# A change to a kernel

A Trainium2 kernel in raw Bass. Each change is traced through the code before it is run; then its result is given, and at the end why.

## The inputs

From the reference program:

~~~python
D_MODEL = 1024
BATCH = 1
SEQ = 256
DEPTH = 2
CHUNK = 64
Q_BLOCK = 128
NORM_EPS = 1e-6
POOL_WIDTH = D_MODEL // 4
POOL_GROUPS = 4
POOL_GROUP_DIM = POOL_WIDTH // POOL_GROUPS
POOL_WINDOWS = (2, 4, 8, 16)
CONV_WIDTH = D_MODEL // 4
CONV_K = 3
SGU_WIDTH = D_MODEL // 4
SGU_GROUPS = 4
SGU_GROUP_DIM = SGU_WIDTH // SGU_GROUPS
SGU_SEG = 128
DIFF_HEADS = 4
DIFF_QK_DIM = 64
DIFF_V_DIM = 2 * DIFF_QK_DIM
ATTN_WIDTH = DIFF_HEADS * DIFF_V_DIM
REL_BUCKETS = 32
REL_MAX_DIST = 128
N_SOFTMAX_MAPS = 2 * DIFF_HEADS
N_BRANCH = 4
D_FF = 2816
N_EXPERTS = 8
TOP_K = 2
D_FF_EXPERT = 3584
N_DENSE = (DEPTH + 1) // 2
N_MOE = DEPTH // 2
OFF_POOL = 0
OFF_CONV = OFF_POOL + POOL_WIDTH
OFF_SGU = OFF_CONV + 3 * CONV_WIDTH
OFF_ATTN = OFF_SGU + 2 * SGU_WIDTH
OFF_GATE = OFF_ATTN + 3 * ATTN_WIDTH
IN_COLS = OFF_GATE + N_BRANCH * D_MODEL
N_MEM = 256
GROUP_WIDTH = 512
D_MIX = 4 * GROUP_WIDTH
RET_HEADS = 4
RET_HEAD_DIM = 128
RET_CHUNK = 128
ROPE_BASE = 10000.0
SSD_HEADS = 8
def setup_inputs(seed=0):
    out = dict(first_inputs(seed))
    for name, value in second_inputs(seed + 1).items():
        if name != "x":
            out[name + "_2"] = value
    return out
def setup_inputs(seed=0):
    import zlib
    import numpy as np
    out = dict(_drawn_inputs(seed))
    spreads = {}
    factors = {'sgu_ln_g': 3.755,
     'k_norm_g': 2.695,
     'post_norm_g_2': 3.976,
     'conv_b_2': 3.446,
     'd_skip_2': 8.0,
     'ssd_norm_g_2': 5.257,
     'mem_norm_g_2': 8.0}
    for name, (base, spread) in spreads.items():
        noise = np.random.default_rng([zlib.crc32(name.encode()), seed]).standard_normal(out[name].shape)
        drawn = base * np.exp(spread * noise) if base else spread * noise
        out[name] = jnp.asarray(drawn.astype(out[name].dtype))
    for name, factor in factors.items():
        out[name] = (out[name] * factor).astype(out[name].dtype)
    return out
~~~

## The kernel

This version passes the check below. Parts that the changes do not touch are left out, as marked.

~~~python
import math
from contextlib import ExitStack
import numpy as np
import concourse.bass as bass
from concourse import mybir
F32 = mybir.dt.float32
U32 = mybir.dt.uint32
I32 = mybir.dt.int32
F32R = mybir.dt.float32r
ALU = mybir.AluOpType
ACT = mybir.ActivationFunctionType
AX = mybir.AxisListType
P = 128
SEQ, D = 256, 1024
TB = SEQ // P
KC = D // P
# ... lines 17 to 26 left out
D_FF, EXPERTS, D_EXP = 2816, 8, 3584
FF_PAIRS = [(j * WIDE, min(WIDE, D_FF - j * WIDE)) for j in range(-(-D_FF // WIDE))]
FF_BOTH = ("FG", len(FF_PAIRS) - 1)
EX_PAIRS = D_EXP // WIDE
# ... lines 31 to 42 left out
CAPACITY = 96
GROUP = 32
TRIPLE = CAPACITY // GROUP
QUADS = P // GROUP
UNITS_OF = (WIDE, 384)
Q_D = D // QUADS
ROUNDS_F = EXPERTS * -(-(SEQ - CAPACITY) // P)
DVE_E = 2
F_CREDIT = 6
NSLOT = 5
# ... lines 53 to 55 left out
NBANK = 8
TILE = 4096
NHIGH = 3
# ... lines 59 to 98 left out
class Ring:
    def __init__(self, n, credit=0):
        self.n, self.used, self.place, self.credit, self.next = n, [0] * n, {}, credit, 0
        self.told, self.telling = [0] * n, {}
    def lay(self, names, trips=1, kept=(), silent=(), offsets=None):
        order, held, s = [], set(), self.next
        if offsets is not None:
            order = [(s + k) % self.n for k in offsets]
            s = (order[-1] + 1) % self.n
        for name in names[len(order):]:
            while s in held:
                s = (s + 1) % self.n
            order.append(s)
            if name[:2] in kept or name[0] in kept:
                held.add(s)
            s = (s + 1) % self.n
        self.next = s
        seen = [0] * self.n
        for name, s in zip(names, order):
            assert name not in self.place, name
            self.place[name] = (s, self.used[s] + seen[s], order.count(s))
            seen[s] += 1
        self.used = [u + trips * p for u, p in zip(self.used, seen)]
        loud = [(name, s) for name, s in zip(names, order) if name not in silent]
        seen = [0] * self.n
        for name, s in loud:
            self.telling[name] = (self.told[s] + seen[s], sum(s == z for _, z in loud))
            seen[s] += 1
        self.told = [u + trips * p for u, p in zip(self.told, seen)]
    def slot(self, name):
        return self.place[name][0]
    def before(self, name, i=None):
# ... lines 131 to 137 left out
class Turns:
    def __init__(self, n, names, trips, credit):
        self.n, self.credit, self.per = n, credit, len(names)
        self.at = {name: k for k, name in enumerate(names)}
        self.used = [len(range(s, trips * self.per, n)) for s in range(n)]
    def turn(self, name, e):
        return e * self.per + self.at[name]
# ... lines 145 to 161 left out
def expert_tiles(r):
# ... lines 163 to 167 left out
    for j in range(EX_PAIRS):
        w += [("EG", r, j), ("EU", r, j)]
    return w + [("ED", r, k) for k in range(EX_CH // 4)]
def expert_slots():
    count = 3 * EX_PAIRS
    assert count % NSLOT == 1 and count // NSLOT == NSLOT - 1
    out, turn = [], 0
    for k in range(count):
        if k and k % (NSLOT - 1) == 0:
            out.append(NSLOT - 1)
        else:
            out.append(turn)
# ... lines 180 to 186 stand in the diff
def attention_step(step):
    out = []
# ... lines 189 to 220 left out
def ffn_jobs():
# ... lines 222 to 228 left out
    j += [("FD", n, b) for n in range(2) for b in range(TB)]
    j += [("FT", len(FF_PAIRS) - 1, b) for b in range(TB)]
# ... lines 231 to 241 stand in the diff
    j += [("Y", r, 0), ("Y", r, 1), ("ET", r, EX_PAIRS - 1)]
    return j
# ... lines 244 to 296 left out
    if kind in ("EG", "EU") and tile[1] == "m":
# ... lines 298 to 305 left out
        return ("M", *tile[1:], 1)
# ... lines 307 to 311 left out
def kernel_program(nc, t):
    token_tiles = expert_tiles("m")
    tiles, banks = Turns(NSLOT, token_tiles, EXPERTS, F_CREDIT), Ring(NBANK)
    raws, tops = Ring(NRAW), Ring(NTOP)
    raws.lay(DENSE)
    tops.lay(TOPS)
# ... lines 318 to 325 left out
    for l in range(LAYERS):
        banks.lay(first_jobs(l), silent=silent)
# ... lines 328 to 333 stand in the diff
    banks.lay(SECOND_JOBS, LAYERS, kept=("OY",), silent=silent)
    tiles_f, banks_f = Ring(NSLOT, F_CREDIT), Ring(NBANK, F_CREDIT)
    tiles_f.lay(expert_tiles("f"), ROUNDS_F, offsets=expert_slots())
    banks_f.lay(expert_jobs("f"), ROUNDS_F, kept=("Y",), silent=silent)
    banks_f.lay([("SF", b, n) for b in range(TB) for n in range(2)])
    ctx = ExitStack()
    with ctx:
        def sb(name, shape, dt=F32):
            return ctx.enter_context(nc.sbuf_tensor(name, shape, dt))
        def sem(name):
            return ctx.enter_context(nc.semaphore(name))
# ... lines 345 to 347 left out
        def rounded(name, shape, at):
            return nc.alloc_sbuf_tensor_at(name, [P, *shape], F32R, offset=at)
# ... lines 350 to 355 left out
        xs, xs_at = placed("xs", [P, TB, D])
# ... lines 357 to 363 left out
        ident, flip, ge, lt, le, ones, slots_row = (consts[:, k, :] for k in range(7))
# ... lines 365 to 367 left out
        ARENA = 25344
        arena, arena_at = placed("arena", [P, ARENA])
# ... lines 370 to 384 left out
        def shaped(v, *shape):
            if len(shape) == 1:
                return v
            names = "abcd"[:len(shape)]
            return v.rearrange(f"p ({' '.join(names)}) -> p {' '.join(names)}",
                               **{k: s for k, s in zip(names[1:], shape[1:])})
# ... lines 391 to 401 left out
        def under(v, n):
            return v.unsqueeze(1).to_broadcast([v.shape[0], n, *v.shape[1:]])
# ... lines 404 to 472 left out
        E = Views()
        w_low = rounded("w_low", [NSLOT, TILE], ring_at)
        w_high = rounded("w_high", [NHIGH, TILE], arena_at + 4 * E.at)
        M = Views(TILE)
# ... lines 477 to 480 left out
        last_kept = arena[:, kept_at:M.at]
        assert M.at <= NHIGH * TILE
        E(NHIGH, TILE)
# ... lines 484 to 489 left out
        mg0_high[0] = rounded("mg0_high_a", [KC // 2, SEQ], arena_at + 4 * E.at)
        hid_e = E(2, WIDE)
# ... lines 492 to 497 stand in the diff
        y_rows = E(D)
        ye_low = rounded("ye_low", [2, WIDE], arena_at + 4 * E.at)
        x_rows = E(D)
# ... lines 501 to 504 left out
        xg = shaped(flat(xT)[:, 0:KC * P], KC, P)
        y_out = shaped(y_rows[:, 0:TRIPLE * Q_D], TRIPLE, Q_D)
        early = Views(NHIGH * TILE)
        mgk_high = rounded("mgk_high", [KC, SEQ], arena_at + 4 * early.at)
        early(KC, SEQ)
        memT_first = early(KC // 2, SEQ)
        early = Views(NHIGH * TILE + TILE + P)
# ... lines 512 to 522 stand in the diff
        mask_strict, mask_incl = C(TRI), C(TRI)
        rope_c, rope_s = C(TB, P), C(TB, P)
        decay = C(4, TRI)
        par = C(96)
        C.line_up()
        post_row = C(D)
# ... lines 529 to 573 left out
        yo = shaped(flat(xz), TB, D)
# ... lines 575 to 577 left out
        hn_dram = nc.dram_tensor("normalised_rows", [SEQ, D], F32, kind="Internal")
        km_dram = nc.dram_tensor("memory_keys", [P, 4 * SEQ], F32, kind="Internal")
        kept_dram = nc.dram_tensor("last_rows", [P, M.at - kept_at], F32, kind="Internal")
        y_dram = nc.dram_tensor("expert_rows", [EXPERTS - 1, CAPACITY, D], F32, kind="Internal")
        raw_full = [sem(f"raw_full{k}") for k in range(NRAW)]
        raw_free = [sem(f"raw_free{k}") for k in range(NRAW)]
# ... lines 584 to 590 stand in the diff
        bank_free = [sem(f"bank_free{k}") for k in range(NBANK)]
        f_tile_full = [sem(f"f_tile_full{k}") for k in range(NSLOT)]
        f_tile_free = [sem(f"f_tile_free{k}") for k in range(NSLOT)]
# ... lines 594 to 608 left out
        hn_y_out, index_ready, rows_fetched = sem("hn_y_out"), sem("index_ready"), sem("rows_fetched")
        sel_ready, f_sel_ready, moe_done, f_done = sem("sel_ready"), sem("f_sel_ready"), sem("moe_done"), sem("f_done")
# ... lines 611 to 630 left out
        x1_in_out_done, asked = sem("x1_in_out_done"), sem("asked")
        def full(job, i=None):
            if job in closes:
                return tile_used(closes[job], i)
            if closing_half(job, i) is not None:
                return raw_used(closing_half(job, i))
            r, s = (banks_f, f_bank_full) if job in banks_f.place else (banks, bank_full)
            return s[r.slot(job)], r.completed(job, i)
# ... lines 639 to 657 left out
        def drained(job, i=None):
            r, s = (banks_f, f_bank_free) if job in banks_f.place else (banks, bank_free)
            return s[r.slot(job)], r.freed(job, i) + 1
# ... lines 661 to 669 left out
        def out_of(job):
            r = banks_f if job in banks_f.place else banks
            return bank[r.slot(job)]
        def head_turn(l, n, b):
            return at(l, 4, (2 * n + b if l == 0 else 2 * b + n) + 1)
        def at(i, per, n):
            return n if i is None else i * per + n
        EX_TILES = 3 * EX_PAIRS
        EG, EU, ED = (lambda p: 2 * p), (lambda p: 2 * p + 1), (lambda k: 2 * EX_PAIRS + k)
# ... lines 679 to 686 left out
        class Steps:
            def __init__(self, eng, s):
                self.eng, self.s, self.n, self.i, self.per = eng, s, 0, None, 0
            def link(self, ins):
                ins.then_inc(self.s, 1)
                self.n += 1
                self.eng.wait_ge(self.s, self.n if self.i is None else self.n + self.i * self.per)
# ... lines 694 to 754 left out
        def _(sp):
            def load(name, e):
                k, n, pieces = sources(name, e)
# ... lines 758 to 762 left out
            def load_further(name, e, i):
                k, n, pieces = sources(name, e)
                s = tiles_f.slot(name)
                sp.wait_ge(f_tile_free[s], tiles_f.freed(name, i))
                sp.sem_inc(asked, 1)
# ... lines 768 to 820 left out
            pieces = [(0, 0, D), (1, 0, WIDE), (1, WIDE, D)]
# ... lines 822 to 826 left out
        def _(pe):
# ... lines 828 to 860 left out
            def weigh(tile, jobs, i=None, x=(xT_high, xT_low), first=True, last=True, outs=None, in_turn=False,
# ... lines 862 to 866 left out
                steps = [(h, [job]) for job in jobs for h in parts] if in_turn else [(h, jobs) for h in parts]
# ... lines 868 to 916 left out
            def turn(job, src, i=None, order=ident):
                o = begin(job, i)
                for k, v in enumerate(src):
                    mm = pe.transpose(o[:, k * P:(k + 1) * P], v, order)
                mm.then_inc(*end(job, i))
# ... lines 922 to 1016 left out
            def mixer(l):
# ... lines 1018 to 1024 left out
                else:
                    pe.wait_ge(*drained(("X", "1", l, 0, 1)))
# ... lines 1027 to 1029 left out
                    pe.wait_ge(*drained(("X", "1", l, 1, 1)))
# ... lines 1031 to 1094 left out
                pe.wait_ge(*drained(("X", "M", l, 0, 1)))
# ... lines 1096 to 1098 left out
                pe.wait_ge(*drained(("X", "M", l, 1, 1)))
# ... lines 1100 to 1105 left out
                pe.wait_ge(*drained(("X", "2", l, 0, 1)))
            def ffn():
# ... lines 1108 to 1115 left out
                pe.wait_ge(*drained(("X", "2", 0, 1, 1)))
# ... lines 1117 to 1141 left out
            def gather(jobs, ready, i=None):
                pe.wait_ge(*ready)
                for hf, job in enumerate(jobs):
                    o = begin(job, i)
                    for k in range(4):
                        c = 4 * hf + k
                        for b in range(TB):
                            mm = pe.matmul(o[:, k * P:(k + 1) * P], xs[:, b, c * P:(c + 1) * P], sel[:, b, :],
                                           start=b == 0, stop=b == TB - 1)
                    mm.then_inc(*end(job, i))
# ... lines 1152 to 1158 left out
            def token_experts(meanwhile):
# ... lines 1160 to 1189 left out
                def down(k, e, o):
# ... lines 1191 to 1193 left out
                    for c in range(4):
                        n = 4 * k + c
                        half = n >= HALF // P
                        b = GROUP * (n - half * HALF // P)
                        for i in range(TRIPLE):
                            for q in range(QUADS):
                                mm = pe.matmul(o[i // 2][GROUP * q:GROUP * (q + 1), Q_D * (i % 2):Q_D * (i % 2 + 1)],
                                               hidT_m[half][:, i, b:b + GROUP],
                                               w[:, c, Q_D * q:Q_D * (q + 1)], start=n == 0 and i != 1,
                                               stop=n == EX_CH - 1 and i != 0)
                            if n == EX_CH - 1 and i == 1:
# ... lines 1205 to 1219 stand in the diff
                    up("EG", 1, e, next_tokens)
                    up("EU", 1, e)
# ... lines 1222 to 1238 stand in the diff
                for e in range(EXPERTS):
                    expert(e, e < EXPERTS - 1)
                return more
            def experts(r, sel_sem):
                def expert(e, follows):
# ... lines 1244 to 1262 left out
                    def turn_hidden(p):
                        pe.wait_ge(*drained(("EU", r, p), e))
# ... lines 1265 to 1276 left out
                    for k in range(EX_PAIRS):
                        pe.wait_ge(*drained(("ET", r, k), e))
                        if k == EX_PAIRS - 1 and follows:
                            pe.wait_ge(*drained(("GX", r, 1), e + 1))
# ... lines 1281 to 1300 left out
                        if k == 3 and follows:
                            gather([("GX", r, 0), ("GX", r, 1)], (sel_sem, e + 2), e + 1)
                gather([("GX", r, 0), ("GX", r, 1)], (sel_sem, 1), 0)
                pe.wait_ge(*drained(("GX", r, 1), 0))
# ... lines 1305 to 1323 left out
            for s in range(NSLOT):
                pe.sem_inc(tile_free[s], F_CREDIT)
# ... lines 1326 to 1357 left out
            pe.wait_ge(*drained(("X", "2", 1, 1, 1)))
# ... lines 1359 to 1584 left out
            with nc.body("tensor_overflow", parent=home):
# ... lines 1586 to 1588 left out
                for s in range(NSLOT):
                    pe.sem_inc(f_tile_free[s], F_CREDIT)
                for s in range(NBANK):
                    pe.sem_inc(f_bank_free[s], F_CREDIT)
# ... lines 1593 to 1600 left out
        def _(pool):
# ... lines 1602 to 1641 left out
            pool.dma_start(brev, bass.AP(bias_dram, 0, [[1, P], [REL, MAPS], [1, SEQ]])).then_inc(brev_in, 16)
# ... lines 1643 to 1656 left out
            for l in range(LAYERS):
# ... lines 1658 to 1660 left out
                if l == 0:
                    pool.wait_ge(*full(("X", "M", 0, 1, 1)))
                    pool.dma_start(norm1_row, t["norm1_g"][1].partition_broadcast(P)).then_inc(norm1_row_in[1], 16)
            pool.wait_ge(*full(("M", 1, 1, 1, 1)))
            pool.dma_start(memS, t["mem_2"][0].rearrange("(b p) d -> p b d", p=P)).then_inc(mem_in, 16)
            pool.wait_ge(hn_y_out, 32)
# ... lines 1667 to 1682 stand in the diff
            for l in range(LAYERS):
                pool.wait_ge(mg_ready, KC + KC // 2 if l == 0 else 3 * KC)
                pool.dma_start(pre_rows[l], t["pre_norm_g_2"][l].partition_broadcast(P)).then_inc(row_in, 16)
                if l == 0:
                    pool.wait_ge(*full("MV1", 0))
                    pool.dma_start(arena[:, 0:2816], t["second_constants"]).then_inc(maps_in, 16)
# ... lines 1689 to 1695 left out
        def _(act):
            steps = Steps(act, act_step)
# ... lines 1698 to 1702 left out
            def inv_root(out, ss, n, signal=None, more=EPS):
# ... lines 1704 to 1707 left out
                else:
                    ins.then_inc(signal, 1)
# ... lines 1710 to 1713 left out
            def high(tag, l, b, some=range(2)):
                for hf in some:
                    job = ("X", tag, l, b, hf)
                    act.wait_ge(*full(job))
                    act.activation(xT_high[:, 4 * hf:4 * hf + 4, b * P:(b + 1) * P], shaped(out_of(job)[:, :], 4, P),
                                   ACT.Copy).then_inc(xt_in, 1)
# ... lines 1720 to 1730 left out
            def split(tile, some=None):
                for h in halves(tile) if some is None else some:
# ... lines 1733 to 1739 left out
                    elif tops.before(half) > 0:
                        act.wait_ge(top_free[tops.slot(half)], tops.before(half))
                        act.wait_ge(raw_low_in, split_at[TOPS[TOPS.index(half) - NTOP]] + 1)
                    act.activation(top_view(half), raw_view(half), ACT.Copy).then_inc(top_in, 1)
            def attention(kind, l, u):
# ... lines 1745 to 1756 left out
                elif kind == "AT":
# ... lines 1758 to 1760 left out
                    act.activation(flat(mixT[:, u % 2])[:, 0:n], out_of(("AT", l, u))[:, 0:n],
                                   ACT.Copy).then_inc(*fr(("AT", l, u)))
                elif kind == "PV":
                    qb, hd = UNITS[u]
                    act.wait_ge(*full(("PV", l, u)))
                    act.activation(o_t[:, qb, hd * P:(hd + 1) * P], out_of(("PV", l, u))[:, 0:P],
                                   ACT.Copy).then_inc(*fr(("PV", l, u)))
# ... lines 1768 to 1775 left out
            def mixer(l):
                if l == 0:
# ... lines 1778 to 1780 left out
                    act.wait_ge(*full(("X", "1", l, 0, 0)))
                    act.activation(x_first, shaped(out_of(("X", "1", l, 0, 0))[:, :], 4, P),
                                   ACT.Copy).then_inc(x_piece_router_high, 1)
# ... lines 1784 to 1786 left out
                    act.activation(first_top[:, 0:2, :], first[:, 0:2, :], ACT.Copy).then_inc(x_piece_router_high, 1)
                    high("1", l, 0, (1,))
                    act.wait_ge(raw_full[raws.slot(DENSE[0])], 16)
                    act.activation(first_top[:, 2:4, :], first[:, 2:4, :], ACT.Copy).then_inc(top_in, 1)
# ... lines 1791 to 1954 left out
            def turned(p):
                k = FF_PAIRS[p][1] // P
                for b in range(TB):
                    job = ("FT", p, b)
                    act.wait_ge(*full(job))
                    act.activation(hidT_high[:, 4 * p:4 * p + k, b * P:(b + 1) * P],
                                   shaped(out_of(job)[:, 0:k * P], k, P), ACT.Copy).then_inc(silu_hidT_in, 1)
            def mem_turned(b):
                for hf in range(2):
                    job = ("X", "E", b, hf)
                    act.wait_ge(*full(job))
                    act.activation((memT_first, memT[1])[hf][:, :, b * P:(b + 1) * P], shaped(out_of(job)[:, :], 4, P),
                                   ACT.Copy).then_inc(*fr(job))
            def output_high(r, e):
                for n in range(2):
                    act.wait_ge(*full(("Y", r, n), e))
                    act.activation(ye_high[:, n, :], out_of(("Y", r, n))[:, :], ACT.Copy).then_inc(ye_high_in[r], 1)
            def last_rows():
                for n in range(2):
                    act.wait_ge(*full(("Y", "m", n), EXPERTS - 1))
# ... lines 1975 to 1983 stand in the diff
                    for i in range(TRIPLE):
                        silu_gate(gated[half][:, i, :], ("EG", "m", half, i), UNITS_OF[half], e)
                def expert(e, follows):
# ... lines 1987 to 1993 stand in the diff
                            act.activation(y_rows[:, n * WIDE:n * WIDE + (WIDE, Q_D)[n]],
                                           out_of(("Y", "m", n))[:, 0:(WIDE, Q_D)[n]], ACT.Copy).then_inc(*fr(("Y", "m", n)))
                        act.wait_ge(*drained(("Y", "m", 1), e))
                        for q in range(QUADS):
                            act.dma_start(y_dram.ap()[e, 0:CAPACITY, Q_D * q:Q_D * (q + 1)].rearrange("(i t) n -> t i n", t=GROUP),
# ... lines 1999 to 2007 stand in the diff
                    act.wait_ge(*drained(("EK", k)))
                act.dma_start(km_dram.ap(), x_rows).then_inc(hn_y_out, 16)
                act.activation(memT[0], memT_first, ACT.Copy).then_inc(mem_copied, 1)
# ... lines 2011 to 2015 left out
            def experts(r):
                names = expert_tiles(r)
                def xg_split(jobs, i=None):
                    for hf, job in enumerate(jobs):
                        act.wait_ge(*full(job, i))
                        act.activation(flat(xg_high[:, 4 * hf:4 * hf + 4, :]), out_of(job)[:, :],
                                       ACT.Copy).then_inc(xg_high_in[r], 1)
                def high(k, e):
# ... lines 2024 to 2026 left out
                    act.activation(high_slot(k), ring[:, slot, :],
                                   ACT.Copy).then_inc(w_high_in[r], 1)
                def expert(e, follows):
                    def hidden_high(p):
                        act.wait_ge(*full(("ET", r, p), e))
                        act.activation(flat(hid_high[:, 4 * p:4 * p + 4, :]), out_of(("ET", r, p))[:, :],
                                       ACT.Copy).then_inc(hid_high_in[r], 1)
# ... lines 2034 to 2057 left out
            act.activation(router_high, router, ACT.Copy).then_inc(x_piece_router_high, 1)
# ... lines 2059 to 2087 left out
            for l in range(LAYERS):
# ... lines 2089 to 2120 left out
                def y_high(k, job, b):
                    act.wait_ge(*full(job, l))
                    act.activation(yT_high[:, 4 * k:4 * k + 4, b * P:(b + 1) * P],
                                   shaped(out_of(job)[:, :], 4, P), ACT.Copy).then_inc(y_in, 1)
                if l == 0:
                    mg_split(0, range(KC // 2, KC))
                    act.activation(memT_kept, memT[0], ACT.Copy).then_inc(mem_copied, 1)
# ... lines 2128 to 2136 left out
                for b in range(TB):
                    for hf in range(2):
                        act.wait_ge(*full(f"P{b}{hf}", l))
                        act.activation(xT_high[:, 4 * hf:4 * hf + 4, b * P:(b + 1) * P],
                                       shaped(out_of(f"P{b}{hf}")[:, :], 4, P), ACT.Copy).then_inc(xt_in, 1)
# ... lines 2142 to 2155 left out
                act.activation(dtT, out_of("DT")[:, 0:SEQ], ACT.Copy).then_inc(*fr("DT"))
# ... lines 2157 to 2165 left out
                for g in range(2):
                    act.wait_ge(*full(f"CB{g}", l))
                    act.activation(cb[g], out_of(f"CB{g}")[:, 0:TRI], ACT.Copy).then_inc(*fr(f"CB{g}"))
# ... lines 2169 to 2252 left out
        def _(dve):
            steps = Steps(dve, dve_step)
# ... lines 2255 to 2327 left out
            def mixer(l):
# ... lines 2329 to 2478 left out
                dve.sem_inc(*fr(("SG", l)))
# ... lines 2480 to 2485 left out
                def merge(i, n, b):
# ... lines 2487 to 2493 left out
                    else:
                        dve.tensor_tensor(g, out_of(job)[:, :], g, ALU.mult).then_inc(*fr(job))
                        dve.wait_ge(*drained(job))
                        dve.tensor_tensor(m, m, g, ALU.add).then_inc(merged_up, 1)
# ... lines 2498 to 2569 left out
            def residual_part(job, n, b):
                dve.wait_ge(*full(job))
                v = h[:, b, n * WIDE:(n + 1) * WIDE]
                dve.tensor_tensor(v, v, out_of(job)[:, :], ALU.add).then_inc(*fr(job))
# ... lines 2574 to 2614 left out
                split(("K", 1), (1,))
                lower("1", 1, 1)
            def prepare_routing():
# ... lines 2618 to 2626 stand in the diff
                row8 = slots_row[:, 0:8]
                dve.wait_ge(*full(("RT",)))
                both = out_of(("RT",))[:, 0:4 * EXPERTS].rearrange("p (b k e) -> p b k e", b=TB, k=2)
                link(dve.tensor_copy(shaped(rt[:, 0:16], TB, 8), both[:, :, 0, :]))
                link(dve.tensor_tensor(shaped(rt[:, 0:16], TB, 8), shaped(rt[:, 0:16], TB, 8), both[:, :, 1, :], ALU.add))
                dve.sem_inc(*fr(("RT",)))
                for b in range(TB):
                    link(dve.max(rt[:, 16 + 8 * b:24 + 8 * b], rt[:, 8 * b:8 * b + 8]))
                for b in range(TB):
                    link(dve.max_index(rt[:, 32 + 8 * b:40 + 8 * b].bitcast(U32), rt[:, 16 + 8 * b:24 + 8 * b],
                                       rt[:, 8 * b:8 * b + 8]))
                link(dve.tensor_copy(rt[:, 48:64], rt[:, 32:48].bitcast(U32)))
                index = shaped(rt[:, 48:64], TB, 8)
# ... lines 2640 to 2642 left out
                dve.tensor_tensor(chosen_r, rt[:, 72:88], rt[:, 88:104], ALU.add).then_inc(clear_rt_mask, 1)
# ... lines 2644 to 2651 left out
            def routing_weights():
# ... lines 2653 to 2657 left out
                for b in range(TB):
                    link(dve.tensor_scalar(comb[:, b, 0:8], rt[:, 72 + 8 * b:80 + 8 * b], rt[:, 68 + b:69 + b], None,
                                           ALU.mult))
                    link(dve.scalar_tensor_tensor(out=comb[:, b, 0:8], in0=rt[:, 88 + 8 * b:96 + 8 * b],
                                                  scalar=rt[:, 70 + b:71 + b], in1=comb[:, b, 0:8], op0=ALU.mult,
                                                  op1=ALU.add))
            def overflow():
                o = out_of(("RK",))
                link(dve.tensor_reduce(rt[:, 164:165], o[:, 16:24], AX.X, ALU.max))
# ... lines 2667 to 2673 stand in the diff
                one = rt[:, 165:167].unsqueeze(2)
                two = rt[:, 167:169].unsqueeze(2)
                link(dve.tensor_copy(one, pos[:, :, bass.ts(e, 1)]))
# ... lines 2677 to 2684 stand in the diff
                inside, number, t = (shaped(rt[:, 16 * k:16 * k + 16], TB, 8) for k in range(3))
                last = EXPERTS - 1
                link(dve.tensor_scalar(inside, pos, float(CAPACITY), None, ALU.is_lt))
                link(dve.scalar_tensor_tensor(out=number, in0=row8, scalar=float(CAPACITY), in1=pos, op0=ALU.mult, op1=ALU.add))
                link(dve.tensor_tensor(number, number, inside, ALU.mult))
                for k in range(2):
                    eq = shaped(rt[:, 72 + 16 * k:88 + 16 * k], TB, 8)
                    link(dve.tensor_tensor(t, eq, number, ALU.mult))
                    link(dve.tensor_reduce(rt[:, 208 + 2 * k:210 + 2 * k], t[:, :, 0:last], AX.X, ALU.add))
                    link(dve.tensor_tensor(t, eq, inside, ALU.mult))
                    link(dve.tensor_reduce(rt[:, 204 + 2 * k:206 + 2 * k], t[:, :, 0:last], AX.X, ALU.add))
                    link(dve.tensor_tensor(rt[:, 204 + 2 * k:206 + 2 * k], rt[:, 204 + 2 * k:206 + 2 * k],
# ... lines 2697 to 2703 stand in the diff
                if k:
                    dve.sem_inc(index_ready, 1)
            def further_ranks():
                pos, comb = shaped(rt[:, 138:156], TB, 9), shaped(rt[:, 104:122], TB, 9)
                further, weight = shaped(rt[:, 0:34], TB, ROUNDS_F + 1), shaped(rt[:, 34:68], TB, ROUNDS_F + 1)
                for k in range(ROUNDS_F // EXPERTS):
                    some = slice(k * EXPERTS, (k + 1) * EXPERTS)
                    link(dve.tensor_scalar(further[:, :, some], pos[:, :, 0:EXPERTS], float(CAPACITY + k * P), None, ALU.subtract))
                    link(dve.tensor_copy(weight[:, :, some], comb[:, :, 0:EXPERTS]))
                link(dve.tensor_tensor(selT[:, :, :], under(slots_row, TB), under(slots_row, TB), ALU.subtract))
# ... lines 2714 to 2724 left out
            def gathered(r, jobs, i):
                for hf, job in enumerate(jobs):
                    dve.wait_ge(xg_high_in[r], at(i, 2, hf + 1))
                    v = flat(xg_high[:, 4 * hf:4 * hf + 4, :]).bitcast(F32)
                    dve.tensor_tensor(flat(xg_low[:, 4 * hf:4 * hf + 4, :]), out_of(job)[:, :], v,
                                      ALU.subtract).then_inc(*fr(job))
            def scattered_block(tag, b, i=None):
                for n in range(2):
# ... lines 2733 to 2735 left out
                    dve.scalar_tensor_tensor(out=v, in0=out_of(job)[:, :], scalar=rt[:, 167 + b:168 + b], in1=v,
                                             op0=ALU.mult, op1=ALU.add).then_inc(*fr(job))
# ... lines 2738 to 2742 left out
            def token_experts():
                choose(0, sel_ready)
                def hidden(half, e):
                    for i in range(TRIPLE):
                        dve.wait_ge(*drained(("EG", "m", half, i), e))
                        dve.wait_ge(*full(("EU", "m", half, i), e))
                        v = gated[half][:, i, :]
                        dve.tensor_tensor(v, v, out_of(("EU", "m", half, i))[:, 0:UNITS_OF[half]],
                                          ALU.mult).then_inc(*fr(("EU", "m", half, i)))
                    for i in range(TRIPLE):
                        dve.wait_ge(*drained(("EU", "m", half, i), e))
                        dve.transpose(hidT_m[half][:, i, :].rearrange("p (t c g) -> p t c g", c=4, g=GROUP),
# ... lines 2755 to 2766 stand in the diff
                        dve.tensor_copy(flat(selT_m[:, 0:2, :]), out_of(("IX", "m"))[:, :]).then_inc(*fr(("IX", "m")))
                        weigh_last(e)
                        chosen_row_numbers()
# ... lines 2770 to 2776 stand in the diff
                            add_chosen(1, k)
                overflow()
# ... lines 2779 to 2783 left out
            def experts(r, signal):
                choose(0, signal)
# ... lines 2786 to 2791 left out
                def expert(e, follows):
                    def gate_up(p):
                        dve.wait_ge(*drained(("EG", r, p), e))
                        dve.wait_ge(*full(("EU", r, p), e))
                        dve.tensor_tensor(hid_e[:, p % 2, :], hid_e[:, p % 2, :], out_of(("EU", r, p))[:, :],
                                          ALU.mult).then_inc(*fr(("EU", r, p)))
# ... lines 2798 to 2852 left out
            with dve.If(more > 0):
# ... lines 2854 to 2856 left out
                dve.sem_inc(moe_done, 1)
# ... lines 2858 to 2867 left out
                dve.sem_inc(f_done, 1)
# ... lines 2869 to 2881 left out
            dve.wait_ge(*drained(("SCL", QUADS - 1)))
            dve.sem_inc(h_new, 1)
            for l in range(LAYERS):
# ... lines 2885 to 2889 left out
                def mem_probs(u):
                    dve.wait_ge(mm_p, at(l, 4, u + 1))
                    dve.sem_inc(*fr(f"LM{u}"))
# ... lines 2893 to 2914 left out
                def segment_maps(k):
                    dve.wait_ge(seg_exp, at(l, 4, k + 1))
                    dve.sem_inc(*fr(f"AR{k}"))
# ... lines 2918 to 2925 left out
                def ssd_out(k):
# ... lines 2927 to 2933 left out
                    dve.sem_inc(*fr(f"PY{k}"))
# ... lines 2935 to 2945 left out
                def stick_logits(hd):
# ... lines 2947 to 2950 left out
                    dve.scalar_tensor_tensor(out=a, in0=out_of(f"LS{hd}")[:, 0:TRI], scalar=HD ** -0.5, in1=mask_strict,
                                             op0=ALU.mult, op1=ALU.add).then_inc(*fr(f"LS{hd}"))
# ... lines 2953 to 2962 left out
                def stick_less(hd):
# ... lines 2964 to 2966 left out
                    dve.sem_inc(sb_d, 1)
                    dve.sem_inc(*fr(f"TS{hd}"))
# ... lines 2969 to 3230 left out
~~~

## The check

Each version is built for the chip and then run in the instruction-level simulator with its race detector on. The run must end, and the outputs must be finite and agree with the reference within bounds. A version can fail by a data race, a semaphore race, a deadlock, NaN or inf, wrong values, a read of memory that it has not written, or a refusal by the build. The simulator fills memory that was never written with NaN and refuses most reads of bytes that still belong to an earlier tile. The race detector takes semaphore waits and drains, with what follows from them, as order. Queue order serves between TensorE's matmuls and transposes, except in the row-tile case below; on another engine it does not order a compute instruction's write after an earlier compute instruction's read, whatever the distance. It also counts as data races, when nothing orders them, two engines on one PSUM bank and 32-partition quadrant, reads included; two matmuls from different row tiles of one tiling mode into one bank and quadrant; and two Pool instructions in which different Q7 cores both read or both write the same 16 partitions, the cores being counted from each operand's start partition. A wait on an engine's compute instruction covers its earlier compute instructions. Most reads of SBUF or PSUM bytes last written under another tensor's name are refused, padding included.

## Change 1, to the kernel above

~~~diff
--- before.py
+++ after.py
@@ -180,7 +180,7 @@
             turn = (turn + 1) % (NSLOT - 1)
     return out
 def expert_banks():
-    return [3, 4, 0, 1, 2, 3, 4, 5, 4, 3, 4, 5, 6, 7, 0, 1, 2]
+    return [0, 1, 2, 3, 4, 5, 4, 3, 4, 5, 6, 7, 0, 1, 2]
 def norm_jobs(*tag, blocks=range(TB)):
     return [("X", *tag, b, hf) for b in blocks for hf in range(2)]
 UNITS = [(qb, h) for qb in range(TB) for h in range(HEADS)]
@@ -231,11 +231,11 @@
     j += norm_jobs("1", 1, blocks=(0,))
     return j
 def expert_jobs(r):
-    j = [("GX", r, 0), ("GX", r, 1)]
     if r == "m":
         groups = lambda kind, half: [(kind, r, half, i) for i in range(TRIPLE)]
-        j += groups("EG", 0) + groups("EU", 0) + [("IX", r)] + groups("EU", 1)
+        j = groups("EG", 0) + groups("EU", 0) + [("IX", r)] + groups("EU", 1)
         return j + [("Y", r, 0), ("Y", r, 1)] + groups("EG", 1)
+    j = [("GX", r, 0), ("GX", r, 1)]
     j += [("EG", r, 0)] + [("SC", r, b, n) for b in range(TB) for n in range(2)] + [("EU", r, 0), ("ST", r)]
     for p in range(1, EX_PAIRS):
         j += [("EG", r, p), ("ET", r, p - 1), ("EU", r, p)]
@@ -328,6 +328,9 @@
         if l == 0:
             banks.lay(ffn_jobs(), kept=("FD",), silent=silent)
     banks.lay([("RT",), *norm_jobs("2", 1, blocks=(1,)), ("EK", 0), ("EK", 1), ("RK",)], silent=silent)
+    first_bank = banks.next
+    banks.lay([("GX", "m", 0), ("GX", "m", 1)], offsets=[3, 4])
+    banks.next = first_bank
     banks.lay(expert_jobs("m"), EXPERTS, kept=("Y",), silent=silent, offsets=expert_banks())
     banks.lay([("SX",)], offsets=[0])
     banks.lay([("SCL", q) for q in range(QUADS)])
@@ -492,6 +495,7 @@
         sel_r = rounded("sel_r", [TB, P], arena_at + 4 * E.at)
         E(TB, P)
         sel = sel_r[:, :, :].bitcast(F32)
+        sel_pieces = rounded("sel_pieces", [TB, TRIPLE * P], arena_at + 4 * (NHIGH * TILE + 3200))
         selT = rounded("selT", [TB, P], arena_at + 4 * E.at)
         E(TB, P)
         ye_high = rounded("ye_high", [2, WIDE], arena_at + 4 * E.at)
@@ -512,11 +516,14 @@
         mgk_low = rounded("mgk_low", [KC, SEQ], arena_at + 4 * early.at)
         early(KC, SEQ)
         kmT_out = shaped(x_rows, 4, SEQ)
+        x_pieces = shaped(x_rows[:, 0:TRIPLE * Q_D], TRIPLE, Q_D)
+        xs_pieces = shaped(arena[:, 0:TB * D], TB, D)
         rt = Views(ARENA - 256)(256)
         lt_r, ones_r, chosen_r = xg_low[:, 0, :], xg_low[:, 1, :], xg_low[:, 2, 0:2 * EXPERTS]
         flag_word = rt[0:1, 200:201].bitcast(I32)
         token_ids = rounded("token_ids", [TB, 8], arena_at + 4 * (ARENA - 256 + 176))
-        next_rows = rt[:, 192:193].bitcast(U32)
+        next_rows = rt[:, 216:216 + TRIPLE].bitcast(U32)
+        piece_of, piece_rows = rt[:, 192:193], rt[:, 220:220 + TRIPLE]
         chosen_rows = rt[:, 193:197].bitcast(U32)
         chosen_weights = rt[:, 204:208]
         C = Views()
@@ -584,7 +591,7 @@
         top_free = [sem(f"top_free{k}") for k in range(NTOP)]
         top_in, raw_low_in = sem("top_in"), sem("raw_low_in")
         silu_hidT_in, y_in, xt_in = sem("silu_hidT_in"), sem("y_in"), sem("xt_in")
-        hidT_turned = sem("hidT_turned")
+        hidT_turned, xg_turned = sem("hidT_turned"), sem("xg_turned")
         tile_full = [sem(f"tile_full{k}") for k in range(NSLOT)]
         tile_free = [sem(f"tile_free{k}") for k in range(NSLOT)]
         bank_full = [sem(f"bank_full{k}") for k in range(NBANK)]
@@ -1205,15 +1212,17 @@
                                 mm.then_inc(*end(("Y", "m", 0)))
                     mm.then_inc(*tile_end(name, e))
                 def expert(e, follows):
-                    pe.wait_ge(*drained(("GX", "m", 1), e))
+                    pe.wait_ge(*((xg_turned, TRIPLE * e) if e else drained(("GX", "m", 1))))
                     up("EG", 0, e)
                     up("EU", 0, e)
                     def next_tokens():
                         if follows:
                             pe.wait_ge(sel_ready, e + 2)
                             o = begin(("IX", "m"), e)
-                            for b in range(TB):
-                                mm = pe.matmul(o[:, 0:8], sel_r[:, b, :], token_ids[:, b, :], start=b == 0, stop=b == TB - 1)
+                            for i in range(TRIPLE):
+                                for b in range(TB):
+                                    mm = pe.matmul(o[:, 8 * i:8 * i + 8], sel_pieces[:, b, P * i:P * (i + 1)],
+                                                   token_ids[:, b, :], start=b == 0, stop=b == TB - 1)
                             mm.then_inc(*end(("IX", "m")))
                         else:
                             turn_sel(("IX", "m"), (0, 1), e)
@@ -1222,17 +1231,13 @@
                     o = [begin(("Y", "m", n), e) for n in range(2)]
                     pe.wait_ge(hidT_turned, 2 * TRIPLE * e + TRIPLE)
                     down(0, e, o)
-                    if follows:
-                        pe.wait_ge(rows_fetched, at(e, 16, 16))
-                        for hf in range(2):
-                            turn(("GX", "m", hf), [x_rows[:, c * P:(c + 1) * P] for c in range(4 * hf, 4 * hf + 4)], e + 1)
-                    else:
+                    if not follows:
                         turn_sel(("SX",), (2,), None)
                     for k in range(1, EX_PAIRS):
                         if 4 * (k + 1) > HALF // P >= 4 * k:
                             pe.wait_ge(hidT_turned, 2 * TRIPLE * (e + 1))
                         down(k, e, o)
-                gather([("GX", "m", 0), ("GX", "m", 1)], (sel_ready, 1), 0)
+                gather([("GX", "m", 0), ("GX", "m", 1)], (sel_ready, 1))
                 pe.wait_ge(flag_ready, 1)
                 more = pe.value_load(flag_word)
                 meanwhile()
@@ -1667,16 +1672,15 @@
             with pool.Fori(0, EXPERTS - 1) as e:
                 pool.wait_ge(index_ready, e + 1)
                 pool.sem_inc(asked, 1)
-                pool.wait_ge(*full(("GX", "m", 1), e))
-                pool.sem_inc(asked, 1)
-                pool.indirect_dma_start(x_rows, None, hn_dram.ap(),
-                                        bass.IndirectOffsetOnAxis(ap=next_rows, axis=0)).then_inc(rows_fetched, 16)
+                for i in range(TRIPLE):
+                    pool.indirect_dma_start(x_pieces[:, i, :], None, hn_dram.ap().rearrange("t (a n) -> (t a) n", a=QUADS),
+                                            bass.IndirectOffsetOnAxis(ap=next_rows[:, i:i + 1], axis=0)).then_inc(rows_fetched, 16)
             rows = y_dram.ap().rearrange("e p d -> (e p) d")
             for b in range(TB):
                 pool.wait_ge(index_ready, EXPERTS + b)
                 if b == 0:
                     pool.wait_ge(hn_y_out, 32 + 16 * QUADS * (EXPERTS - 1))
-                    pool.wait_ge(*full(("GX", "m", 1), EXPERTS - 1))
+                    pool.wait_ge(xg_turned, TRIPLE * (EXPERTS - 1))
                 for k, v in enumerate((y_rows, x_rows)):
                     pool.indirect_dma_start(v, None, rows, bass.IndirectOffsetOnAxis(
                         ap=chosen_rows[:, 2 * k + b:2 * k + b + 1], axis=0)).then_inc(rows_fetched, 16)
@@ -1975,9 +1979,9 @@
                     act.activation(flat(y_last)[:, n * WIDE:(n + 1) * WIDE] if n == 0 else y_last[:, 2, :],
                                    out_of(("Y", "m", n))[:, 0:(WIDE, Q_D)[n]], ACT.Copy).then_inc(*fr(("Y", "m", n)))
             def token_experts():
-                def gathered(i):
+                def gathered():
                     for hf in range(2):
-                        act.wait_ge(*full(("GX", "m", hf), i))
+                        act.wait_ge(*full(("GX", "m", hf)))
                         act.activation(flat(xg[:, 4 * hf:4 * hf + 4, :]), out_of(("GX", "m", hf))[:, :],
                                        ACT.Copy).then_inc(*fr(("GX", "m", hf)))
                 def hidden(half, e):
@@ -1987,7 +1991,6 @@
                     hidden(0, e)
                     hidden(1, e)
                     if follows:
-                        gathered(e + 1)
                         act.wait_ge(hn_y_out, at(e, 16 * QUADS, 32))
                         for n in range(2):
                             act.wait_ge(*full(("Y", "m", n), e))
@@ -1999,9 +2002,12 @@
                                           y_out[GROUP * q:GROUP * (q + 1), :, :]).then_inc(hn_y_out, 16)
                 act.wait_ge(rt_weights, 1)
                 act.activation(rt[:, 66:68], rt[:, 64:66], ACT.Exp).then_inc(rt_weights, 1)
-                gathered(0)
+                gathered()
                 act.wait_ge(norm_x, 8)
-                act.dma_start(hn_dram.ap().rearrange("(b p) d -> p b d", p=P), xs[:]).then_inc(hn_y_out, 16)
+                for b in range(TB):
+                    steps.link(act.activation(xs_pieces[:, b, :].rearrange("p (a c i) -> p a c i", a=QUADS, i=GROUP),
+                                              xs[:, b, :].rearrange("p (c a i) -> p a c i", a=QUADS, i=GROUP), ACT.Copy))
+                act.dma_start(hn_dram.ap().rearrange("(b p) d -> p b d", p=P), xs_pieces).then_inc(hn_y_out, 16)
                 for k in range(2):
                     copy_out(kmT_out[:, 2 * k:2 * k + 2, :], ("EK", k), scale=HD ** -0.5)
                 for k in range(2):
@@ -2618,9 +2624,13 @@
                 link(dve.memset(rt[:, 167:169], 0.0))
                 link(dve.tensor_tensor(hid_e[:, 0, 0:P], ident, slots_row, ALU.mult))
                 link(dve.tensor_reduce(rt[:, 197:198], hid_e[:, 0, 0:P], AX.X, ALU.add))
+                link(dve.tensor_reduce(shaped(hid_e[:, 1, 0:QUADS], QUADS), shaped(ident, QUADS, GROUP), AX.X, ALU.add))
+                link(dve.tensor_tensor(hid_e[:, 1, 0:QUADS], hid_e[:, 1, 0:QUADS], slots_row[:, 0:QUADS], ALU.mult))
+                link(dve.tensor_reduce(piece_of, hid_e[:, 1, 0:QUADS], AX.X, ALU.add))
+                link(dve.tensor_scalar(rt[:, 197:198], rt[:, 197:198], float(QUADS), None, ALU.mult))
                 link(dve.memset(rt[:, 208:216], 0.0))
                 for b in range(TB):
-                    link(dve.tensor_scalar(token_ids[:, b, :], rt[:, 208:216], rt[:, 197:198], float(b * P), ALU.add, ALU.add))
+                    link(dve.tensor_scalar(token_ids[:, b, :], rt[:, 208:216], rt[:, 197:198], float(QUADS * b * P), ALU.add, ALU.add))
                 link(dve.memset(rt[:, 104:122], 0.0))
                 link(dve.memset(rt[:, 138:156], -1.0))
             def route():
@@ -2667,7 +2677,7 @@
                 dve.sem_inc(*fr(("RK",)))
                 link(dve.tensor_scalar(rt[:, 200:201].bitcast(I32), rt[:, 164:165], float(CAPACITY), None, ALU.is_gt))
                 dve.sem_inc(flag_ready, 1)
-            def choose(e, signal, scattered_next=None):
+            def choose(e, signal=None, scattered_next=None, pieces=False):
                 pos, comb = shaped(rt[:, 138:156], TB, 9), shaped(rt[:, 34:68], TB, ROUNDS_F + 1)
                 if signal is f_sel_ready:
                     pos = shaped(rt[:, 0:34], TB, ROUNDS_F + 1)
@@ -2677,8 +2687,17 @@
                 if scattered_next is not None:
                     link(dve.tensor_copy(two, comb[:, :, bass.ts(scattered_next, 1)]))
                 for b in range(TB):
-                    ins = dve.tensor_scalar(sel_r[:, b, :], slots_row, rt[:, 165 + b:166 + b], None, ALU.is_equal)
-                ins.then_inc(signal, 1)
+                    place = rt[:, 165 + b:166 + b]
+                    if pieces:
+                        v = sel_pieces[:, b, :].rearrange("p (i a j) -> p i a j", i=TRIPLE, j=GROUP)
+                        slots = shaped(slots_row[:, 0:CAPACITY], TRIPLE, GROUP).unsqueeze(2)
+                        ins = dve.tensor_scalar(v, slots.to_broadcast([P, TRIPLE, QUADS, GROUP]), place, None, ALU.is_equal)
+                    else:
+                        ins = dve.tensor_scalar(sel_r[:, b, :], slots_row, place, None, ALU.is_equal)
+                if signal is not None:
+                    ins.then_inc(signal, 1)
+                else:
+                    link(ins)
             def chosen_row_numbers():
                 pos = shaped(rt[:, 138:156], TB, 9)[:, :, 0:EXPERTS]
                 row8 = under(slots_row[:, 0:8], TB)
@@ -2697,7 +2716,7 @@
                                            rt[:, 68 + 2 * k:70 + 2 * k], ALU.mult))
                 dve.tensor_copy(chosen_rows, rt[:, 208:212]).then_inc(index_ready, 1)
             def add_chosen(b, k):
-                dve.wait_ge(rows_fetched, 16 * (EXPERTS - 1 + 2 * b + 2))
+                dve.wait_ge(rows_fetched, 16 * (TRIPLE * (EXPERTS - 1) + 2 * b + 2))
                 link(dve.scalar_tensor_tensor(out=h[:, b, :], in0=(y_rows, x_rows)[k],
                                               scalar=rt[:, 204 + 2 * k + b:205 + 2 * k + b], in1=h[:, b, :],
                                               op0=ALU.mult, op1=ALU.add))
@@ -2755,12 +2774,17 @@
                                       gated[half][:, i, :].rearrange("p (t f c) -> p t c f", c=4, f=GROUP)).then_inc(hidT_turned, 1)
                 def expert(e, follows):
                     if follows:
-                        dve.wait_ge(*full(("GX", "m", 1), e))
-                        choose(e + 1, sel_ready)
+                        if e == 0:
+                            dve.wait_ge(*full(("GX", "m", 1)))
+                        if e + 1 == EXPERTS - 1:
+                            choose(e + 1)
+                        choose(e + 1, sel_ready, pieces=True)
                     hidden(0, e)
                     dve.wait_ge(*full(("IX", "m"), e))
                     if follows:
-                        link(dve.tensor_copy(next_rows, out_of(("IX", "m"))[:, 0:1]))
+                        index = shaped(out_of(("IX", "m"))[:, 0:8 * TRIPLE], TRIPLE, 8)[:, :, 0]
+                        link(dve.tensor_scalar(piece_rows, index, piece_of, None, ALU.add))
+                        link(dve.tensor_copy(next_rows, piece_rows))
                         dve.sem_inc(*fr(("IX", "m")))
                         dve.sem_inc(index_ready, 1)
                     else:
@@ -2770,7 +2794,12 @@
                         for k in range(2):
                             add_chosen(0, k)
                     hidden(1, e)
-                    if not follows:
+                    if follows:
+                        dve.wait_ge(rows_fetched, 16 * TRIPLE * (e + 1))
+                        for i in range(TRIPLE):
+                            dve.transpose(xg[:, :, GROUP * i:GROUP * (i + 1)],
+                                          x_pieces[:, i, :].rearrange("p (c g) -> p c g", g=GROUP)).then_inc(xg_turned, 1)
+                    else:
                         dve.wait_ge(*full(("SX",)))
                         dve.tensor_copy(selT_m[:, 2, :], out_of(("SX",))[:, 0:SEQ]).then_inc(*fr(("SX",)))
                         for k in range(2):
~~~

### Trace

1. The diff, hunk by hunk.
   - `expert_banks` loses its leading 3, 4. `expert_jobs("m")` loses its two GX jobs.
   - GX "m" is laid once at offsets [3, 4], then `banks.next` is restored.
   - New F32R tensor `sel_pieces` [128, 2, 384], at arena word 12288+3200 = 15488.
   - New views: `x_pieces` (x_rows 0:768), `xs_pieces` (arena 0:2048), `next_rows` (rt 216:219), `piece_of` (rt 192), `piece_rows` (rt 220:223). New semaphore `xg_turned`.
   - PE: new wait at the start of an expert, three IX groups, no GX transposes after the first gather.
   - Pool: three indirect DMAs per trip, a GX wait and one `asked` increment removed, a final wait on `xg_turned`.
   - ACT: `gathered` runs once; rows are permuted into `xs_pieces` before the hn_dram store.
   - DVE: `piece_of` and scaled `token_ids`; `choose` with pieces; new index arithmetic; three transposes into `xg`; new `rows_fetched` counts.

2. Banks. Let s be `first_bank`. The old list gave GX s+3, s+4, EG0 s..s+2, EU0 s+3..s+5, IX s+4, EU1 s+3..s+5, Y s+6, s+7, EG1 s..s+2. The new list has 3+3+1+3+2+3 = 15 entries for 15 jobs, on the same physical banks. `self.next` ends at s+3 as before, so SX keeps its bank. The GX lay adds one use to each of s+3 and s+4 before EU0 counts. PE calls `gather(...)` with i None, and ACT frees each GX once through `fr`. EU0 at e=0 therefore follows one real free. The lay passes no `silent`, but GX ends with `then_inc(*end(job, i))`, so it is loud. The counts agree.

3. Do the three IX groups in one bank damage each other? Group i writes columns 8i..8i+7 and runs b=0 then b=1 before the next group starts. A later start clears the bank's bits but not its data, as the Trainium skill's PSUM page states, and every earlier group is already closed. No partial sum is lost.

4. Index arithmetic. `ident` viewed as [4, 32] and reduced gives 1 at a = p//32. Times `slots_row[:, 0:4]` and reduced, that gives `piece_of` = p//32. rt 197 is p, then 4p, so `token_ids` = 4(p+128b), at most 1020. Is F32R precision a danger? A multiple of 4 up to 1020 has the significand of a number up to 255, which the old code already used.
   `sel_pieces` column 128i+32a+j is 1 where position = 32i+j. IX partition 32a+j, group i, hence holds 4·token, and adding a yields row 4·token+a. Empty slots give row a. The largest row is 1023 of 1024, inside `hn_dram` viewed as (t a) n.

5. Layout of the rows. ACT writes `xs_pieces` as (a c i) from xs as (c a i), with c=8, a=4, i=32. Piece a of token t is thus the 256 words x[t, 128c+32a+g]. Partition 32a+j of `x_pieces[:, i, :]` receives piece a of slot 32i+j. The 32x32 transposes give xg[32a+g, c, 32i+j] = x[token, 128c+32a+g], which is the K-chunk layout of the old GX transposes. Both APs are [128, 8, 32], and the blocks stay within a quadrant, as the skill's VectorE page requires. Slots 96..127 of xg keep the finite values of the first gather.

6. `sel_pieces`: 768 words, 15488..16256. `memT_first` occupies 14336..15360 and `mgk_low` starts at 12288+4096+128 = 16512, so neither overlaps. The allocations on the left-out lines 484 to 489 and 501 to 504 cannot be checked. DVE writes all 768 words under this name before PE reads them: the operand view [128, 3, 4, 32] covers 384 columns for each b. PE waits `sel_ready` e+2; `choose(0)` gives 1 and each pieces call gives one more. The next write follows DVE's `full(IX, e)`, so PE's reads are done.

7. `choose(7)` writes `sel_r` in expert 6 with no signal and goes through `link(ins)`, so the following rewrite of rt 165:167 is ordered after its reads. PE's last reads of `sel_r` were the first gather, and DVE waited `full(GX 1)` at e=0. PE's `turn_sel` in expert 7 follows `sel_ready` 8, which covers that earlier DVE write. The tests `e == 0` and `e + 1 == EXPERTS - 1` need a Python e; DVE's driving loop is on left-out lines, while PE's prints `for e in range(EXPERTS)`.

8. `xs_pieces` at arena 0:2048. ACT writes it after `gathered()`, that is after full GX, so PE's earlier matmuls are done. ACT links both copies before the DMA. Could a later write hit the DMA's reads? M views begin at word 4096, so token-expert buffers there are clear. ACT's own later `hn_y_out` wait at 32 covers both stores, and Pool waits `hn_y_out` 32 before its loop, ahead of the `second_constants` load. `act.activation(memT[0], memT_first, ...)` follows the store with no wait printed. The place of `memT[0]` is left out, so no overlap is shown.

9. `x_rows`. At e=0 it was the km store's source, and Pool's wait for 32 covers that. At e≥1 its last readers are DVE's transposes of e-1. `dve.sem_inc(index_ready, 1)` alone would not prove those complete, but `link(dve.tensor_copy(next_rows, ...))` just before it waits on a later DVE instruction, which covers them. The removed Pool wait on GX is thus replaced. After the loop, `pool.wait_ge(xg_turned, 21)` protects the refetch into x_rows.

10. `rows_fetched`. After trip e the total is 48(e+1), and DVE waits exactly that. The next trip's DMAs need `index_ready` e+2, which DVE gives only afterwards, so no later DMA can fill the count. This answers the DMA page's warning about shared semaphores. At the end `add_chosen` waits 16(21+2) = 368 and 16(21+4) = 400; the printed increments give 336+32 and then +32. `next_rows` is rewritten only after the previous fetches were waited for. `asked` drops by one per trip; SP's `load_further` also increments it, and no printed line waits on it.

11. `xg` hazards. DVE transposes after `hidden(1, e)`, which waits drained EG1 and full EU1 for all i. PE's `up` calls for EG0, EU0, EG1 and EU1 have then finished reading xg. ACT's first copy into xg precedes PE's `drained(GX 1)`, so it precedes these too. PE expert e+1 waits `xg_turned` 3(e+1); three increments per trip supply it, giving 3 at e=0, 12 at e=3 and 21 at e=6. The reads are under xT's name, as are the writes.

12. Cycle check. DVE gives `index_ready` before `hidden(1)`. Pool fetches without waiting on PE inside an expert. PE's `down` needs `hidT_turned`, which DVE gives before it waits for the fetch. ACT waits on full Y, which PE reaches. At e=7 no fetch is awaited. No cycle appears.

13. Operand legality. `index` is a strided [128, 3] PSUM read with an SBUF pointer scalar, and DVE may take one PSUM tensor input. The ACT views have three free dims. rt 216:223 lies beyond the printed uses (208:216 at most), and `token_ids` ends at 192 where `piece_of` starts.

14. No printed line yields a fault. The riskiest access is the DVE transposes' write to xg from the refetched `x_pieces`. It is closed by `dve.wait_ge(rows_fetched, 16 * TRIPLE * (e + 1))` and by the EU1 waits in `hidden(1, e)`. The remaining doubt is the unseen placement around arena words 0:2048 and 15488:16256. The forecast is a pass.

Verdict before the run: it passes the check (chance of passing: 77 in 100).

### Result

The version passed the check. It also gave the right result on a Trainium2 chip.

## Why change 1 passed

A near version was refused by the build:

~~~text
AssertionError: matmul: the stationary operand (lhsT) lowers to [[256, 128], [0, 4], [1, 32]], which must be a [K, M] pattern with exactly one free dimension (got 3 dims including the partition dim); slice or rearrange lhsT so its free dims merge (the compiler back end: "RHS AP can only have one free dimension")
  line 1244, in token_experts: expert(e, e < EXPERTS - 1)
  line 1228, in expert: up("EG", 1, e, next_tokens)
  line 1188, in up: between()
  line 1223, in next_tokens: mm = pe.matmul(o[:, 8 * i:8 * i + 8], under(sel_r[:, b, GROUP * i:GROUP * (i + 1)], QUADS),
~~~

From that version to this one:

~~~diff
--- before.py
+++ after.py
@@ -496,4 +496,5 @@
         E(TB, P)
         sel = sel_r[:, :, :].bitcast(F32)
+        sel_pieces = rounded("sel_pieces", [TB, TRIPLE * P], arena_at + 4 * (NHIGH * TILE + 3200))
         selT = rounded("selT", [TB, P], arena_at + 4 * E.at)
         E(TB, P)
@@ -1221,5 +1222,5 @@
                             for i in range(TRIPLE):
                                 for b in range(TB):
-                                    mm = pe.matmul(o[:, 8 * i:8 * i + 8], under(sel_r[:, b, GROUP * i:GROUP * (i + 1)], QUADS),
+                                    mm = pe.matmul(o[:, 8 * i:8 * i + 8], sel_pieces[:, b, P * i:P * (i + 1)],
                                                    token_ids[:, b, :], start=b == 0, stop=b == TB - 1)
                             mm.then_inc(*end(("IX", "m")))
@@ -2677,5 +2678,5 @@
                 link(dve.tensor_scalar(rt[:, 200:201].bitcast(I32), rt[:, 164:165], float(CAPACITY), None, ALU.is_gt))
                 dve.sem_inc(flag_ready, 1)
-            def choose(e, signal, scattered_next=None):
+            def choose(e, signal=None, scattered_next=None, pieces=False):
                 pos, comb = shaped(rt[:, 138:156], TB, 9), shaped(rt[:, 34:68], TB, ROUNDS_F + 1)
                 if signal is f_sel_ready:
@@ -2687,6 +2688,15 @@
                     link(dve.tensor_copy(two, comb[:, :, bass.ts(scattered_next, 1)]))
                 for b in range(TB):
-                    ins = dve.tensor_scalar(sel_r[:, b, :], slots_row, rt[:, 165 + b:166 + b], None, ALU.is_equal)
-                ins.then_inc(signal, 1)
+                    place = rt[:, 165 + b:166 + b]
+                    if pieces:
+                        v = sel_pieces[:, b, :].rearrange("p (i a j) -> p i a j", i=TRIPLE, j=GROUP)
+                        slots = shaped(slots_row[:, 0:CAPACITY], TRIPLE, GROUP).unsqueeze(2)
+                        ins = dve.tensor_scalar(v, slots.to_broadcast([P, TRIPLE, QUADS, GROUP]), place, None, ALU.is_equal)
+                    else:
+                        ins = dve.tensor_scalar(sel_r[:, b, :], slots_row, place, None, ALU.is_equal)
+                if signal is not None:
+                    ins.then_inc(signal, 1)
+                else:
+                    link(ins)
             def chosen_row_numbers():
                 pos = shaped(rt[:, 138:156], TB, 9)[:, :, 0:EXPERTS]
@@ -2767,5 +2777,7 @@
                         if e == 0:
                             dve.wait_ge(*full(("GX", "m", 1)))
-                        choose(e + 1, sel_ready)
+                        if e + 1 == EXPERTS - 1:
+                            choose(e + 1)
+                        choose(e + 1, sel_ready, pieces=True)
                     hidden(0, e)
                     dve.wait_ge(*full(("IX", "m"), e))
~~~

The place most easily broken is the one-hot operand of the index matmul. The gather now needs, for each group i, slot column 32i+j repeated for four values of a, so that output partition 32a+j receives four times its token's number, to which the Vector engine then adds `piece_of`, which is a. The near version made the repeat as a view, `under(sel_r[:, b, GROUP * i:GROUP * (i + 1)], QUADS)`. The build refused it: the stationary operand lowers to `[[256, 128], [0, 4], [1, 32]]`, and the message's rule is that lhsT must be a [K, M] pattern "with exactly one free dimension". A step of 0 cannot merge with the step of 1.

This version writes the repeat out. `dve.tensor_scalar(v, slots.to_broadcast([P, TRIPLE, QUADS, GROUP]), place, None, ALU.is_equal)` reads the broadcast on the Vector engine and fills `sel_pieces`. `sel_pieces[:, b, P * i:P * (i + 1)]` is then 128 adjacent words, one free dimension.

The new writes are ordered: `choose(e + 1, sel_ready, pieces=True)` signals PE's `pe.wait_ge(sel_ready, e + 2)`, and DVE's `dve.wait_ge(*full(("IX", "m"), e))` precedes the next rewrite. `sel_r`, still read by the last `turn_sel`, is filled by `choose(e + 1)` when e + 1 is 7.

The trace in hindsight. The forecast was right. Steps 6 and 7 close the order of the `sel_pieces` and `sel_r` writes, but step 13, on operand legality, never tests the matmul's stationary operand, the one the near version failed on. The placements in step 13 hold: `token_ids` has TB × 8 = 16 words from rt 176, so 176..191, and "rt 216:223" is read with an exclusive end. Step 12 is false in "At e=7 no fetch is awaited": in expert 7 `add_chosen` waits on `rows_fetched` for the rows fetched from `y_dram`, at the 368 and 400 that step 10 counts. Its conclusion stands, because Pool's printed waits before those fetches need only the work of experts 0 to 6 and signals that DVE has already given. Steps 6, 7 and 8 met left-out lines: neighbours of words 15488..16256, DVE's driving loop, and where `memT[0]` lies. The pass shows no fault there in the simulated run; the chip's result was right too.

To carry over. When a matmul's stationary operand becomes a broadcast or rearranged view, check that its free dims merge into one; if a step of 0 prevents that, the repeated columns can be written out by an engine, as here, with that write ordered before the matmul.
